# A change to a kernel

A Trainium2 kernel in raw Bass. Each change is traced through the code before it is run; then its result is given, and at the end why.

## The inputs

From the reference program:

~~~python
D_MODEL = 1024
BATCH = 1
SEQ = 256
DEPTH = 2
N_A_LAYERS = DEPTH // 2
N_B_LAYERS = DEPTH - N_A_LAYERS
LRU_WIDTH = D_MODEL * 3 // 2
LRU_BLOCKS = 16
LRU_BLOCK_W = LRU_WIDTH // LRU_BLOCKS
CONV_WIDTH = 4
LRU_C = 8.0
N_Q_HEADS = 16
N_KV_HEADS = 2
GROUP = N_Q_HEADS // N_KV_HEADS
HEAD_DIM = 64
ATT_WIDTH = N_Q_HEADS * HEAD_DIM
WINDOW = 128
BLOCK = 128
EPS = 1e-6
DEPTH_2 = 1
N_HEADS_MOBA = 8
N_HEADS_SB = 8
D_MOBA = N_HEADS_MOBA * HEAD_DIM
D_SB = N_HEADS_SB * HEAD_DIM
MOBA_BLOCK = 256
MOBA_TOP_K = 3
Q_CHUNK = 128
ROPE_THETA = 500000.0
ROPE_DIM = HEAD_DIM // 4
D_FF = 2816
FFN_RES = 0.5
D_IN = 3 * D_MOBA + 3 * D_SB + 2 * D_MODEL
NEG = -1e30
_drawn_inputs = setup_inputs
def setup_inputs(seed=0):
    out = dict(first_inputs(seed))
    for name, value in second_inputs(seed + 1).items():
        if name != "x":
            out[name + "_2"] = value
    return out
def setup_inputs(seed=0):
    import zlib
    import numpy as np
    out = dict(_drawn_inputs(seed))
    spreads = {}
    factors = {'a_norm_g': 5.197,
     'a_gate_r_b': 8.0,
     'a_gate_i_b': 8.0,
     'kv_norm_g': 8.0,
     'k_norm_g': 8.0,
     'b_norm_g': 8.0,
     'q_norm_g': 8.0,
     'sinks': 41.343,
     'ffn1_norm_2': 21.744,
     'mix_norm_2': 21.824,
     'b_gate_2': 200.0,
     'ffn2_norm_2': 23.864}
    for name, (base, spread) in spreads.items():
        noise = np.random.default_rng([zlib.crc32(name.encode()), seed]).standard_normal(out[name].shape)
        drawn = base * np.exp(spread * noise) if base else spread * noise
        out[name] = __import__('jax').numpy.asarray(drawn.astype(out[name].dtype))
    for name, factor in factors.items():
        out[name] = (out[name] * factor).astype(out[name].dtype)
    return out
~~~

## The kernel

This version passes the check below. Parts that the changes do not touch are left out, as marked.

~~~python
from contextlib import ExitStack
import numpy as np
import concourse.bass as bass
from concourse import mybir
F32 = mybir.dt.float32
F32R = mybir.dt.float32r
I32 = mybir.dt.int32
ACT = mybir.ActivationFunctionType
ALU = mybir.AluOpType
AX = mybir.AxisListType
P = 128
T = 256
TB = T // P
D = 1024
KD = D // P
LRU = 1536
LT = LRU // P
LB = 96
LG = 4
CONV = 4
LRU_C = 8.0
HD = 64
NQ = 16
NH = 8
DFF = 2816
FT = DFF // P
EPS = 1e-6
SCALE = HD ** -0.5
FFN_RES = 0.5
SLOPES = [float(np.float32(2.0 ** (-8.0 * (h + 1) / NQ))) for h in range(NQ)]
SC = T + P
BIG = 1e30
TWO_PI = 2.0 * np.pi
ROUND = 1.5 * 2.0 ** 23
TURN_1 = 6.28125
TURN_2 = float(np.float32(np.round((TWO_PI - TURN_1) * 2.0 ** 19) / 2.0 ** 19))
TURN_PARTS = [TURN_1, TURN_2, TWO_PI - TURN_1 - TURN_2]
# ... lines 38 to 47 stand in the diff
def half_of(chunk):
    return 2 * chunk + 2 * sum(h <= 2 * chunk + 2 * g for g, h in enumerate(H_RI))
CONV_W, CONV_B, BR, BI, LAM = 0, 48, 60, 72, 84
ROWS_A = 96
KV_G, B_G, F1_G, MIX_G, F2_G, FIN_G, B_GATE, K_G, Q_G = 0, 8, 16, 24, 32, 40, 48, 64, 65
ROWS_B = 66
ROT = 8
IDENT, TRI, DIST, CMASK, SBMASK, FREQ = 0, 128, 256, 512, 768, 1152
N_CONST = FREQ + ROT
HEAD_ROOT = {5: (0, 1), 6: (2,), 8: (3,)}
HEAD_TURN = {6: (0, 1), 8: (2,), 9: (3,), 11: (4,)}
LAG = 4
MIX_TURN = {5: 0, 6: 1, 9: 2, 10: 3}
MIX_TWO = ((4, 5), (7, 0), (4, 5))
MOBA_FILL = [1] * 12
STICK_FILL = [1, 2, 2, 1, 1, 2, 1, 1, 2, 1, 0, 2, 0]
def fill(counts, first, r):
    return range(first + sum(counts[:r]), first + sum(counts[:r + 1]))
def swa_bank(s):
    return 0 if s == 2 else 4 if s >= 5 else 4 + s % 2
def turn_bank(n):
    return 3 if n == 3 else 6 + n % 2
def score_bank(n):
    return (0, 1, 5, 7)[n % 4] if n < NQ else (0, 1, 2, 3, 0, 1, 6, 7)[n - NQ]
def stick_bank(n):
    return (0, 1, 2, 3, 0, 1, 6, 7)[n]
POOL_SUMS = []
DVE_SUMS = [1, 2, 3, 4]
MERGED = [(0, 1), (1, 1), (2, 2), (4, 2), (6, 2)]
WARM = (8, 3)
TOKEN_BANKS = [(0, 0), (0, 1), (1, 0), (1, 1)]
def ffn_two(n, j, u):
    return ((3, 1), (2, 0))[j][u] if n == 0 and j < 2 else 2 - 2 * (j % 2) + u
# ... lines 81 to 103 left out
def build(nc, I, out):
    ctx = ExitStack()
    with ctx:
        def sb(name, shape, dt=F32):
            return ctx.enter_context(nc.sbuf_tensor(name, shape, dt))
        def sem(name):
            return ctx.enter_context(nc.semaphore(name))
        stage = sb("stage", [P, 2, 2, HALF])
        w_hi = sb("w_hi", [P, RING, HALF], F32R)
        w_lo = sb("w_lo", [P, RING, HALF], F32R)
        gate_st = sb("gate_st", [P, 2, 2, GATE_COLS])
        xres = sb("xres", [P, KD, T])
        acts = sb("acts", [P, 30, 2, T], F32R)
        a_hi, a_lo = acts[:, :, 0, :], acts[:, :, 1, :]
# ... lines 118 to 122 left out
        par_a = sb("par_a", [P, ROWS_A])
        par_b = sb("par_b", [P, ROWS_B])
        con = sb("con", [P, N_CONST])
        ones = sb("ones", [P, P])
        eps = sb("eps", [P, 1])
        pos = sb("pos", [P, TB], I32)
        angle = sb("angle", [P, 3, TB * ROT])
        sink = sb("sink", [P, NQ])
        cosine = sb("cosine", [P, TB, 2 * ROT])
        sine = sb("sine", [P, TB, 2 * ROT])
        half_pi = sb("half_pi", [P, 1])
        q_gain = sb("q_gain", [P, 1])
        lam = sb("lam", [P, 8, LT])
        n_ms = sb("n_ms", [P, TB])
        n_std = sb("n_std", [P, TB])
        n_rstd = sb("n_rstd", [P, TB])
        spread = sb("spread", [P, T])
        fin_gain = sb("fin_gain", [P, D])
        fin_ms, fin_ba = sb("fin_ms", [P, 4]), sb("fin_ba", [P, TB])
        head_sq = sb("head_sq", [P, 5 * 8])
        head_std = sb("head_std", [P, 5 * 8])
        head_inv = sb("head_inv", [P, 5 * 8])
        top = sb("top", [P, 2 * (NQ + NH)])
        ntop = sb("ntop", [P, 2 * (NQ + NH)])
        rsum = sb("rsum", [P, 2 * (NQ + NH)])
        rden = sb("rden", [P, 2 * (NQ + NH)])
        two = [ctx.enter_context(nc.psum_tensor(f"bank{2 * b}", [P, 2, 512], F32)) for b in range(4)]
        bank = [two[b // 2][:, b % 2, :] for b in range(8)]
        def tiles(t, n=1):
            return arena[:, t:t + n, :].rearrange("p t n -> p (t n)")
        flat = arena[:, :, :].rearrange("p t n -> p (t n)")
        SQ, XNF = 24, 32
# ... lines 155 to 161 stand in the diff
        rows_n_in, rows_a_in, rows_b_in = sem("rows_n_in"), sem("rows_a_in"), sem("rows_b_in")
# ... lines 163 to 168 stand in the diff
        std_ready, rstd_ready, rb_ready, rb_sb = sem("std_ready"), sem("rstd_ready"), sem("rb_ready"), sem("rb_sb")
        xn_ready, xh_ready, xl_ready = sem("xn_ready"), sem("xh_ready"), sem("xl_ready")
        xh_second = sem("xh_second")
        par_t, par_ready, lam_e, lam_step, lam_ready = (
            sem(n) for n in ("par_t", "par_ready", "lam_e", "lam_step", "lam_ready"))
        conv_b, conv_s, conv_x, xbh, xbl = sem("conv_b"), sem("conv_s"), sem("conv_x"), sem("xbh"), sem("xbl")
        ri_sig = sem("ri_sig")
        lru_a, lru_t, lru_aa, lru_m, lru_s, lru_bx, lru_b, lru_h, lru_silu = (
            sem(n) for n in ("lru_a", "lru_t", "lru_aa", "lru_m", "lru_s", "lru_bx", "lru_b", "lru_h", "lru_silu"))
        gate_raw, y_f, y_hi, y_lo = sem("gate_raw"), sem("y_f"), sem("y_hi"), sem("y_lo")
        qg_ready, sink_col = sem("qg_ready"), sem("sink_col")
        hn_inv = sem("hn_inv")
        v_raw, tok_raw = sem("v_raw"), sem("tok_raw")
        sq_add, sq_sum, sq_half = sem("sq_add"), sem("sq_sum"), sem("sq_half")
        q_raw, hn_sq, hn_sum, hn_std, hn_tok, hn_turn, hn_done = (
            sem(n) for n in ("q_raw", "hn_sq", "hn_sum", "hn_std", "hn_tok", "hn_turn", "hn_done"))
        bias_ready, s_done, s_max, s_neg, p_exp, den_inv, p_norm, p_last, t_done, t_out, o_done, o_out = (
            sem(n) for n in ("bias_ready", "s_done", "s_max", "s_neg", "p_exp", "den_inv", "p_norm", "p_last",
                             "t_done", "t_out", "o_done", "o_out"))
        ff_g, ff_u, m_val = sem("ff_g"), sem("ff_u"), sem("m_val")
        ff_low, ff_add, down_low = sem("ff_low"), sem("ff_add"), sem("down_low")
        silu_b, gate_up, yb_f, yb_hi, yb_lo = (sem(n) for n in ("silu_b", "gate_up", "yb_f", "yb_hi", "yb_lo"))
        ff_silu, ff_f, ff_hi, ff_lo = sem("ff_silu"), sem("ff_f"), sem("ff_hi"), sem("ff_lo")
        trig_s, trig_r, trig_abs, trig_ready = sem("trig_s"), sem("trig_r"), sem("trig_abs"), sem("trig_ready")
        m_raw, rope_a, rope_done = sem("m_raw"), sem("rope_a"), sem("rope_done")
        rope_turn, rope_out = sem("rope_turn"), sem("rope_out")
        z_done, z_sb, sb_abs, sb_exp, sb_ln, sp_done, c_done, d_done, w_exp = (
            sem(n) for n in ("z_done", "z_sb", "sb_abs", "sb_exp", "sb_ln", "sp_done", "c_done", "d_done", "w_exp"))
        sp_hi, sp_lo, tri_in = sem("sp_hi"), sem("sp_lo"), sem("tri_in")
        ym_hi, ym_lo, g_sig = sem("ym_hi"), sem("ym_lo"), sem("g_sig")
        br_done, mg_a, mg_b, mg_f, mg_hi, mg_lo = (
            sem(n) for n in ("br_done", "mg_a", "mg_b", "mg_f", "mg_hi", "mg_lo"))
        fin_acc, fin_sq, fin_g, fin_bias, fin_std, fin_inv = (
            sem(n) for n in ("fin_acc", "fin_sq", "fin_g", "fin_bias", "fin_std", "fin_inv"))
        fin_gain_in, fin_a, fin_d, out_done = sem("fin_gain_in"), sem("fin_a"), sem("fin_d"), sem("out_done")
        def source(n):
            for g, h in enumerate(H_RI):
                if n in (h, h + 1):
                    return (gate_st, gate_hi)[g // 2][:, g % 2, n - h, :], gate_in[g // 2], 16 * 2 * len(GATE_PIECES)
# ... lines 208 to 213 left out
        def score_buf(n):
            at = 24 * T + n % (LAG + 1) * (SC + 2)
            return flat[:, at:at + SC + 2]
# ... lines 217 to 219 left out
        def prob_t(n):
            after = 24 * T + (LAG + 1) * (SC + 2)
            six = (after, after + SC, 59 * T, 59 * T + SC, 38 * T, 45 * T)
            at = six[n % 6]
            return flat[:, at:at + SC]
# ... lines 225 to 230 left out
        def stick_two(n):
            two_parts = acts[:, 16 + 2 * (n % 2):18 + 2 * (n % 2), :, :].rearrange("p k s t -> p (k s t)")
            return two_parts[:, 0:SC], two_parts[:, SC:2 * SC]
        tri, all_ones = acts[:, 24, 0, 0:P], acts[:, 24, 0, P:T]
# ... lines 235 to 249 left out
        def _(sp):
            xt = I["x"].rearrange("o (b p) d -> p (o b) d", p=P)
            for tb in range(TB):
                sp.dma_start(x_tok[:, tb, :], xt[:, tb, :]).then_inc(x_in[tb], 16)
            def load(chunk, src, first=None):
                n = src.shape[1] // 2
                for h in range(2):
                    if first is not None:
                        sp.wait_ge(w_done, first + h)
                    sp.dma_start(stage[:, chunk % 2, h, :].rearrange("p (b n) -> p b n", b=n),
# ... lines 260 to 265 left out
                return half_of(chunk) + 1
            def stream(chunk, n, view):
                j = 0
                while j < n and chunk + j < C_G + 2:
                    load(chunk + j, view(j), split(chunk + j - 2) if chunk + j >= 2 else None)
                    j += 1
                turns = (n - j) // 2
                if turns > 1:
                    base = split(chunk + j - 2)
                    with sp.Fori(0, turns) as i:
                        for b in range(2):
                            load(chunk + j + b, view(i * 2 + (j + b)), base + 2 * b + i * 4)
                    j += 2 * turns
                for r in range(j, n):
                    load(chunk + r, view(r), split(chunk + r - 2))
            def pairs(chunk, wa, wb):
                base = split(chunk - 2)
                with sp.Fori(0, DFF // T) as i:
                    load(chunk, col(wa, i), base + i * 4)
                    load(chunk + 1, col(wb, i), base + 2 + i * 4)
            def col_pairs(chunk, n, w):
                base = split(chunk - 2)
                with sp.Fori(0, n) as i:
                    for b in range(2):
                        load(chunk + b, w.rearrange("(k p) n -> p k n", p=P)[:, 4 * b:4 * b + 4, bass.ds(i * (2 * T), 2 * T)],
                             base + 2 * b + i * 4)
            w_in, w_out = I["a_w_in"][0], I["a_w_out"][0]
            load(C_X, col(w_in, 0))
            for first, name, n in ((CONV_B, "a_conv_b", LT), (BR, "a_gate_r_b", LT), (BI, "a_gate_i_b", LT),
                                   (LAM, "a_lambda", LT)):
                sp.dma_start(rows_a[first:first + n, :], I[name].rearrange("o (k p) -> (o k) p", p=P))\
                    .then_inc(rows_a_in, 16)
# ... lines 298 to 305 stand in the diff
            stream(C_Q, 8, lambda j: col(I["b_w_in"][0], j))
            stream(C_BO, 4, lambda j: row(I["b_w_out"][0], j))
            pairs(C_F1, I["ffn1_w_gate_2"][0], I["ffn1_w_up_2"][0])
            stream(C_D1, 11, lambda j: row(I["ffn1_w_down_2"][0], j))
            col_pairs(C_MIX, 3, I["w_in_2"][0])
            stream(C_MIX + 6, 14, lambda j: col(I["w_in_2"][0], j + 6))
            stream(C_BR, 2, lambda j: row(I["w_branch_moba_2"][0], j))
            stream(C_BR + 2, 2, lambda j: row(I["w_branch_sb_2"][0], j))
            stream(C_WO, 4, lambda j: row(I["w_out_2"][0], j))
            pairs(C_F2, I["ffn2_w_gate_2"][0], I["ffn2_w_up_2"][0])
            stream(C_D2, 11, lambda j: row(I["ffn2_w_down_2"][0], j))
            o = out.rearrange("o (b p) (h n) -> (o b) h p n", p=P, h=2)
            for q in range(4):
                sp.wait_ge((fin_a, fin_d)[q % 2], q // 2 + 1)
                sp.dma_start(o[q // 2, q % 2], tiles(8 + 2 * q, 2)).then_inc(out_done, 16)
            sp.wait_ge(out_done, 64)
        @block.gpsimd
        def _(pool):
            pool.memset(ones[:, :], 1.0).then_inc(set_done, 1)
# ... lines 325 to 331 stand in the diff
                    blocks = I[name][0].rearrange("(g b) i j -> b i g j", b=4)
                    for b, r, n, p, c in GATE_PIECES:
                        pool.dma_start(place[p:p + n, :, w, c:c + LB], blocks[b, r:r + n, 2 * pair:2 * pair + 2, :])\
                            .then_inc(gate_in[pair], 16)
            for first, name, n in ((F1_G, "ffn1_norm_2", KD), (MIX_G, "mix_norm_2", KD), (F2_G, "ffn2_norm_2", KD),
                                   (B_GATE, "b_gate_2", 2 * KD), (B_G, "b_norm_g", KD)):
                pool.dma_start(rows_b[first:first + n, :], I[name].rearrange("o (k p) -> (o k) p", p=P))\
                    .then_inc(rows_b_in, 16)
            for first, name in ((KV_G, "kv_norm_g"), (FIN_G, "final_norm_2")):
                pool.dma_start(rows_b[first:first + KD, :], I[name].rearrange("(k p) -> k p", p=P))\
                    .then_inc(rows_b_in, 16)
            for h in range(2):
                pool.dma_start(rows_b[K_G:K_G + 1, h * HD:(h + 1) * HD], I["k_norm_g"].rearrange("(o d) -> o d", o=1))\
                    .then_inc(rows_b_in, 16)
                pool.dma_start(rows_b[Q_G:Q_G + 1, h * HD:(h + 1) * HD], I["q_norm_g"]).then_inc(rows_b_in, 16)
            pool.dma_start(con[:, P:N_CONST], I["constants"][:, P:N_CONST]).then_inc(con_in, 16)
# ... lines 348 to 354 stand in the diff
                    .then_inc(lru_bx, 1)
            for g in range(LG):
                pool.wait_ge(lru_a, g + 1)
                pool.wait_ge(lru_bx, g + 1)
                pool.tensor_tensor(tiles(XB + 3 * g, 3), tiles(AA + 3 * g, 3), tiles(AA + 3 * g, 3), ALU.mult)\
                    .then_inc(lru_aa, 1)
            def square_sums(n):
                def plus(a, b, w):
                    pool.tensor_tensor(tiles(SQ + a, w), tiles(SQ + a, w), tiles(SQ + b, w), ALU.add).then_inc(sq_add, 1)
                pool.wait_ge(xl_ready, KD * (n + 2))
                pool.wait_ge(sq_ready, 4 * n)
                done = 3 * POOL_SUMS.index(n)
                plus(0, 2, 2)
                plus(4, 6, 2)
                pool.wait_ge(sq_add, done + 2)
                plus(0, 4, 2)
                pool.wait_ge(sq_add, done + 3)
                pool.tensor_tensor(tiles(SQ), tiles(SQ), tiles(SQ + 1), ALU.add).then_inc(sq_sum, 1)
            def normalise(n):
                pool.wait_ge(den_inv, n + 1)
                for q, s in enumerate(score_parts(n, 0)):
                    pool.tensor_scalar(s, s, rden[:, 2 * n + q:2 * n + q + 1], 1.0, ALU.mult, ALU.mult).then_inc(p_norm, 1)
            def sinks_beside(n):
                s = score_buf(n)
                pool.tensor_copy(s[:, P:P + 1], sink[:, n:n + 1])
                pool.tensor_copy(s[:, SC + 1:SC + 2], sink[:, n:n + 1]).then_inc(sink_col, 1)
            pool.wait_ge(con_in, 16)
            pool.wait_ge(hn_done, 1)
            pool.wait_ge(sink_in, 16)
            for r in range(-3, NQ + 2):
                if 0 <= r + 2 < NQ:
                    sinks_beside(r + 2)
# ... lines 387 to 393 left out
            pool.dma_start(fin_gain[:, :], I["final_norm_2"].rearrange("(o d) -> o d", o=1).to_broadcast([P, D]))\
# ... lines 395 to 402 left out
        def _(pe):
            SPLIT = ((w_hi, a_hi), (w_hi, a_lo), (w_lo, a_hi))
            def passes(dst, slot, c, k, start, stop):
                for n, (w, a) in enumerate(SPLIT):
                    mm = pe.matmul(dst, w[:, slot, c:c + P],
                                   a[:, k, :] if isinstance(k, int) else a[:, bass.ds(k, 1), :],
                                   start=start and n == 0, stop=stop and n == 2, skip_group_check=True)
                return mm
            def by_token(dst, slot, c, n, k, tb, start, stop):
                for i, (w, a) in enumerate(SPLIT):
                    mm = pe.matmul(dst, a[:, k, tb * P:(tb + 1) * P], w[:, slot, c:c + n],
                                   start=start and i == 0, stop=stop and i == 2, skip_group_check=True)
                return mm
            def turn_ahead(k):
# ... lines 417 to 421 left out
                if k == 2:
                    pe.wait_ge(par_ready, 1)
# ... lines 424 to 426 left out
            def col_half(chunk, h, b, first_tile=0, normed=None, ready=None, token=False):
# ... lines 428 to 432 left out
                for kk in range(4):
# ... lines 434 to 441 left out
                    if token:
                        for tb in range(TB):
                            mm = by_token(bank[b][:, tb * T:(tb + 1) * T], half % RING, kk * T, T,
                                          first_tile + k, tb, k == 0 and tb == 0, k == KD - 1)
                        continue
                    for m in range(2):
                        mm = passes(bank[b][:, m * T:(m + 1) * T], half % RING, kk * T + m * P,
                                    first_tile + k, k == 0 and m == 0, k == KD - 1)
                mm.then_inc(ring_free, 1)
            def wide_half(chunk, h, p, normed=None, ready=None):
                half = half_of(chunk) + h
                pe.wait_ge(w_done, half + 1 if ready is None else ready)
                for kk in range(4):
# ... lines 455 to 457 left out
                    for m in range(2):
                        c = kk * T + m * P
                        if k == 0:
                            pe.matmul(two[p][:, m, :], w_hi[:, half % RING, c:c + P], wide(acts[:, k, :, :]),
                                      start=True, stop=False, skip_group_check=True)
                        mm = pe.matmul(two[p][:, m, 0:T], w_lo[:, half % RING, c:c + P], a_hi[:, k, :],
                                       start=False, stop=False, skip_group_check=True)
                        if k:
                            mm = pe.matmul(two[p][:, m, :], w_hi[:, half % RING, c:c + P], wide(acts[:, k, :, :]),
                                           start=False, stop=k == KD - 1, skip_group_check=True)
                mm.then_inc(ring_free, 1)
            def token_piece(chunk, j, banks, normed=None):
                half = half_of(chunk) + j
                pe.wait_ge(w_done, half + 1)
                for kk in range(2):
# ... lines 473 to 475 left out
                    for tb in range(TB):
                        mm = by_token(bank[banks[tb]][:, :], half % RING, kk * 2 * T, 2 * T, k, tb, k == 0, k == KD - 1)
# ... lines 478 to 481 left out
            def row_half(chunk, h, k, acc=(0, 1, 2, 3), first=False, last=None, ready=None, later=None):
                half = half_of(chunk) + h
                pe.wait_ge(w_done, half + 1 if ready is None else ready)
                for m in range(KD):
                    if later is not None and m == KD // 2:
                        pe.wait_ge(*later)
                    mm = passes(bank[acc[m // 2]][:, (m % 2) * T:(m % 2 + 1) * T], half % RING, m * P, k,
                                first and m % 2 == 0, last is not None)
# ... lines 490 to 494 left out
            def row_by_token(half, k, tb, h):
                slot, t, c = half % RING, slice(tb * P, (tb + 1) * P), slice(h * 512, (h + 1) * 512)
                for w, a in ((w_hi, a_lo), (w_lo, a_hi), (w_hi, a_hi)):
                    mm = pe.matmul(token_bank(tb, h)[:, :], a[:, k, t], w[:, slot, c], start=False, stop=w is w_hi and a is a_hi,
                                   skip_group_check=True)
                return mm
            def down_by_token(c_down, first):
                pe.wait_ge(x_ready, 20)
                for tb, h in TOKEN_BANKS:
                    for q in range(4):
                        pe.matmul(token_bank(tb, h)[:, q * P:(q + 1) * P], xres[:, 4 * h + q, tb * P:(tb + 1) * P], ident,
                                  is_transpose=True, start=q == 0, stop=False, skip_group_check=True)
                for c in range(10):
                    pe.wait_ge(ff_lo, first + c + 1)
# ... lines 509 to 514 left out
                pe.wait_ge(ff_lo, first + 11)
# ... lines 516 to 520 left out
            def row_tail(chunk, k, acc=(0, 1, 2, 3), last=None):
                half = half_of(chunk)
                pe.wait_ge(w_done, half + 2)
                for b in range(4):
                    for h in range(2):
                        for m in (2 * b, 2 * b + 1):
                            mm = passes(bank[acc[b]][:, (m % 2) * T:(m % 2 + 1) * T], (half + h) % RING, m * P, k + h,
# ... lines 528 to 532 left out
            def down_unit(half, k, m, start=False, stop=False):
                w, b = slice(m * P, (m + 1) * P), bank[down_bank(m)]
                both = wide(acts[:, k, :, :]) if isinstance(k, int) else acts[:, bass.ds(k, 1), :, :]
                high = a_hi[:, k, :] if isinstance(k, int) else a_hi[:, bass.ds(k, 1), :]
                pe.matmul(b[:, :], w_hi[:, half % RING, w], both, start=start, stop=False, skip_group_check=True)
                return pe.matmul(b[:, 0:T], w_lo[:, half % RING, w], high, start=False, stop=stop, skip_group_check=True)
            def mean_squares(n, b):
                pe.wait_ge(sq_sum, n)
                for tb in range(TB):
                    mm = pe.matmul(bank[b][:, tb:tb + 1], tiles(SQ)[:, tb * P:(tb + 1) * P], ones[:, 0:1],
                                   start=True, stop=True)
                mm.then_inc(ms_ready, 1)
            def roots(n, b):
                pe.wait_ge(rstd_ready, n + 1)
                for tb in range(TB):
                    mm = pe.matmul(bank[b][:, tb * P:(tb + 1) * P], n_rstd[:, tb:tb + 1].to_broadcast([P, P]),
                                   ident, start=True, stop=True)
                mm.then_inc(rb_ready, 1)
            def warm(n):
                for _ in range(n):
                    pe.matmul(bank[4][:, 0:P], ones[:, :], ones[:, :], start=True, stop=True)
            pe.wait_ge(set_done, 1)
            warm(WARM[0])
            pe.wait_ge(id_in, 16)
            pe.wait_ge(rows_n_in, 16)
            pe.transpose(bank[7][:, 0:KD], rows_n[:, :], con[0:KD, IDENT:IDENT + KD]).then_inc(par_t, 1)
            for tb in range(TB):
                pe.wait_ge(x_in[tb], 16)
                for m in range(KD):
                    c = (m % 2) * T + tb * P
                    mm = pe.transpose(bank[m // 2][:, c:c + P], x_tok[:, tb, m * P:(m + 1) * P], ident)
                    if tb == 1 and m % 2:
                        mm.then_inc(acc_done, 1)
            warm(WARM[1])
            turn_ahead(0)
# ... lines 568 to 588 stand in the diff
                    pe.wait_ge(par_ready, 1)
                if c >= 2:
                    pe.wait_ge(conv_x, 2 * (c - 1))
                col_chunk(C_X + c, 4 + c % 2, normed=0)
                if c == 0:
                    pe.wait_ge(rows_a_in, 16 * 5)
                    pe.transpose(bank[7][:, 0:ROWS_A], rows_a[:, :], con[0:ROWS_A, IDENT:IDENT + ROWS_A])\
                        .then_inc(par_t, 1)
                if c == 3:
                    pe.wait_ge(x_ready, 4)
                    gates(0)
            for g in range(1, LG):
                gates(g)
            pe.wait_ge(conv_x, LT)
            for c in range(6):
                if c == 2:
                    pe.wait_ge(ri_sig, 2 * LG)
                if c >= 3:
                    pe.wait_ge(gate_raw, c - 2)
                col_chunk(C_G + c, gate_bank(c))
                if c == 2:
                    pe.wait_ge(rows_b_in, 16 * 11)
                    pe.transpose(bank[6][:, 0:ROWS_B], rows_b[:, :], con[0:ROWS_B, IDENT:IDENT + ROWS_B])\
                        .then_inc(par_t, 1)
            for c in range(5):
                for h in range(2):
                    pe.wait_ge(y_lo, (2 * c + h) // 3 + 1)
                    row_half(C_AO + c, h, 8 + 2 * c + h, first=c == 0 and h == 0)
            pe.wait_ge(y_lo, LG)
            row_tail(C_AO + 5, 18, last=acc_done)
            def head_turn(n):
                pe.wait_ge(hn_tok, n + 1)
# ... lines 621 to 671 left out
            def turn(n):
# ... lines 673 to 681 left out
                for c in range(3):
                    at = c * P + (c > 0)
                    mm = pe.transpose(bank[2 + n % 2][:, c * P:(c + 1) * P], p[:, at:at + P], ident)
                mm.then_inc(t_done, 1)
            def values_of_two(n, o, v, w):
                c = (n // 2 % 2) * T
                for i in range(2):
                    pe.matmul(bank[o][i * HD:(i + 1) * HD, c:c + T], v[i][0], w[i][:, 0:T], start=True, stop=False,
                              skip_group_check=True)
                for i in range(2):
                    pe.matmul(bank[o][i * HD:(i + 1) * HD, c + P:c + T], v[i][1], w[i][:, T:SC], start=False, stop=True,
                              skip_group_check=True).then_inc(o_done, 1)
            def gated_out(c, h):
# ... lines 695 to 698 left out
                row_half(C_BO + c, h, 8 + 2 * c + h, acc=(0, 1, 4, 5), first=c == 0 and h == 0,
# ... lines 700 to 703 left out
            for g in range(6):
# ... lines 705 to 712 left out
                if g >= 2:
                    first = 4 * g - 8
                    pe.wait_ge(t_out, first + 4)
# ... lines 716 to 719 left out
                    kv = first // 8 * HD
                    v = [vt[:, tb * P + kv:tb * P + kv + HD] for tb in range(TB)]
                    for n in (first, first + 2):
# ... lines 723 to 741 left out
            def ffn(n, c_pair, c_down, normed):
                first = n * (FT // 2)
                def pair(j, i=0, normed=None):
# ... lines 745 to 758 left out
                pair(0, normed=normed)
                pair(1)
                pair(2)
                with pe.Fori(0, (FT // 2 - 3) // 2) as i:
                    pair(3, i)
                    pair(4, i)
                if n == 1:
                    down_by_token(c_down, first)
# ... lines 767 to 775 left out
                for part in ((4, 5, 6, 7), (0, 1, 2, 3)):
                    if part[0] == 0:
                        pe.wait_ge(ff_add, FT)
                    for h in range(2):
                        for m in part:
                            mm = down_unit(base + h, 8 + h, m, start=h == 0)
                        if part[0] == 0:
# ... lines 783 to 802 left out
            VALUES = (4, 5, 10, 11)
            def mix_half(j):
# ... lines 805 to 814 left out
                if h == 0 and c >= 9:
                    p = c - 2
                    before = sum(v < p for v in VALUES)
                    if p in VALUES:
                        pe.wait_ge(m_val, before + 1)
                    else:
                        pe.wait_ge(m_raw, p - before + 1)
# ... lines 822 to 863 left out
            for r in range(NH + 5):
# ... lines 865 to 881 left out
                if 2 <= r < NH + 2:
# ... lines 883 to 891 left out
                    pe.matmul(sums[:, 0:SC], tri, sp_h, start=True, stop=False, skip_group_check=True)
                    pe.matmul(sums[:, P:T], all_ones, sp_h[:, T:SC], start=False, stop=False, skip_group_check=True)
                    pe.wait_ge(sp_lo, n + 1)
                    pe.matmul(sums[:, 0:SC], tri, sp_l, start=False, stop=False, skip_group_check=True)
                    pe.matmul(sums[:, P:T], all_ones, sp_l[:, T:SC], start=False, stop=True, skip_group_check=True)\
# ... lines 897 to 901 left out
                    pe.wait_ge(ym_lo, h // 4 + 1)
                    pe.wait_ge(z_sb, NH)
                    for a in (h, h + 2):
                        values_of_two(a, 6 + h // 4,
                                      [[v[:, tb * 512 + i * HD:tb * 512 + (i + 1) * HD] for tb in range(TB)]
                                       for i in (a, a + 1)], [stick_z(a), stick_z(a + 1)])
                for j in fill(STICK_FILL, 24, r):
                    mix_half(j)
            pe.wait_ge(d_done, NH)
            for c in range(2):
                for h in range(2):
                    row_half(C_BR + c, h, 8 + 2 * c + h, first=c == 0 and h == 0, last=br_done if c and h else None)
            pe.wait_ge(m_raw, 16)
            pe.wait_ge(ym_lo, 4)
            for c in range(2):
                for h in range(2):
                    row_half(C_BR + 2 + c, h, 12 + 2 * c + h, acc=(4, 5, 6, 7), first=c == 0 and h == 0,
                             last=br_done if c and h else None)
            pe.wait_ge(mg_a, 4)
            for c in range(3):
                for h in range(2):
                    pe.wait_ge(mg_lo, sum(t <= 2 * c + h for t, _ in MERGED))
                    row_half(C_WO + c, h, 16 + 2 * c + h, first=c == 0 and h == 0)
            pe.wait_ge(mg_lo, len(MERGED))
            row_tail(C_WO + 3, 22, last=acc_done)
            ffn(1, C_F2, C_D2, normed=5)
        @block.scalar
        def _(act):
            def f(out_, in_, func, **kw):
                return nc.scalar.activation(out_, in_, func, **kw)
            def hi(n, i=0, step=0):
                if n >= half_of(C_END):
# ... lines 934 to 939 stand in the diff
            def root(n):
                act.wait_ge(ms_ready, TB + n)
                f(n_std[:, :], bank[{2: 6, 4: 4}.get(n, 2)][:, 0:TB], ACT.Sqrt, scale=1.0 / D, bias=eps[:, 0:1])\
                    .then_inc(std_ready, 1)
            def gained_hi(s, dst, k):
                f(a_hi[:, dst + k, :], xres[:, k, :], ACT.Identity, scale=GAINS[s][:, k:k + 1])\
                    .then_inc(xh_second if s == 2 else xh_ready, 1)
            def norm(n, half, sets):
                act.preload_act_table(ACT.Sqrt)
                for h in range(2):
                    hi(half + h)
                def squares(b):
                    f(tiles(SQ + 2 * b, 2), wide(xres[:, 2 * b:2 * b + 2, :]), ACT.Square).then_inc(sq_ready, 1)
                for b in range(4):
                    act.wait_ge(x_ready, 4 * n + b + 1)
                    for k in (2 * b, 2 * b + 1):
                        gained_hi(*sets[0], k)
                    if b == (1 if n == 3 else 3):
                        hi(half + 2)
                    if n == 3:
                        if b in (0, 2):
                            squares(b // 2)
                    elif len(sets) == 1:
                        squares(b)
                    elif b:
                        for k in (2 * b - 2, 2 * b - 1):
                            gained_hi(*sets[1], k)
                if len(sets) > 1:
                    gained_hi(*sets[1], KD - 2)
                    gained_hi(*sets[1], KD - 1)
                hi(half + 3)
                if n == 3:
# ... lines 972 to 977 left out
            act.dma_start(ident, I["constants"][:, IDENT:IDENT + P]).then_inc(id_in, 16)
            act.dma_start(rows_n[:, :], I["a_norm_g"].rearrange("o (k p) -> (o k) p", p=P)).then_inc(rows_n_in, 16)
# ... lines 980 to 983 left out
            act.wait_ge(set_done, 2)
# ... lines 985 to 996 left out
            f(w_hi[:, 0, 0:2 * T], stage[:, 0, 0, 0:2 * T], ACT.Copy).then_inc(w_first_hi, 1)
            act.wait_ge(rstd_ready, 1)
            rooted_x(1)
            act.wait_ge(par_ready, 1)
            normalised_hi(0)
            f(w_hi[:, 0, 2 * T:HALF], stage[:, 0, 0, 2 * T:HALF], ACT.Copy).then_inc(hi_done, 1)
# ... lines 1003 to 1020 left out
            gate_end = {H_RI[g] + 1: g for g in range(LG)}
            for n in range(half_of(C_G)):
# ... lines 1023 to 1031 left out
                if n in x_end:
                    c = x_end[n]
                    if c == 0:
                        act.wait_ge(par_ready, 2)
# ... lines 1036 to 1045 left out
                if n in gate_end:
                    g = gate_end[n]
                    for q in range(6):
# ... lines 1049 to 1052 left out
                        if q % 3 == 2:
                            y.then_inc(ri_sig, 1)
            def decay(g):
                act.wait_ge(ri_sig, 2 * g + 1)
                for m in range(3):
                    t = 3 * g + m
                    s = f(tiles(AA + t), tiles(RR + t), ACT.Exp, scale=lam[:, 7, t:t + 1])
# ... lines 1060 to 1068 left out
            for g in range(LG):
# ... lines 1070 to 1155 left out
            def softmax_exp(n, sinks):
# ... lines 1157 to 1159 left out
                for q, s in enumerate(score_parts(n, sinks)):
                    at = slice(2 * n + q, 2 * n + q + 1)
                    e = f(s, s, ACT.Exp, bias=ntop[:, at], accum_out=rsum[:, at])
# ... lines 1163 to 1210 left out
            def ffn(n, c_pair, c_down):
                first, base = n * (FT // 2), half_of(c_pair) + 4
                def pair(j, i=0):
# ... lines 1214 to 1229 left out
                    act.wait_ge(ff_g, first + j + 1 + i * 2)
# ... lines 1231 to 1236 left out
                    act.wait_ge(ff_f, first + j + 1 + i * 2)
                    f(a_hi[:, bass.ds(i * 4 + (8 + 2 * j), 2) if j >= 3 else slice(8 + 2 * j, 10 + 2 * j), :],
                      each(tiles(44 + 2 * (j % 2), 2)), ACT.Copy).then_inc(ff_hi, 1)
                for j in range(3):
                    pair(j)
                with act.Fori(0, (FT // 2 - 3) // 2) as i:
                    pair(3, i)
                    pair(4, i)
# ... lines 1245 to 1262 left out
            def mix_values(c):
# ... lines 1264 to 1269 left out
                for tb in range(TB):
                    at = 20 * T + tb * 512 + (c % 2) * T
                    v = f(flat[:, at:at + T], bank[4 + c % 2][:, tb * T:(tb + 1) * T], ACT.Identity,
# ... lines 1273 to 1332 left out
            for i, (t, n) in enumerate(MERGED):
# ... lines 1334 to 1367 left out
        def _(dve):
            def lo(n, i=0, step=0):
# ... lines 1370 to 1374 left out
                dve.tensor_tensor(w_lo[:, n % RING, 0:w], src, w_hi[:, n % RING, 0:w].bitcast(F32), ALU.subtract)\
                    .then_inc(w_done, 1)
            def low(dst, src, n):
                return dve.tensor_tensor(a_lo[:, dst:dst + n, :], each(src), a_hi[:, dst:dst + n, :].bitcast(F32), ALU.subtract)
# ... lines 1379 to 1398 left out
            def gained_lo(s, dst, k):
# ... lines 1400 to 1403 left out
                dve.scalar_tensor_tensor(a_lo[:, dst + k, :], xres[:, k, :], GAINS[s][:, k:k + 1],
                                         a_hi[:, dst + k, :].bitcast(F32), ALU.mult, ALU.subtract).then_inc(xl_ready, 1)
# ... lines 1406 to 1441 left out
            dve.tensor_copy(par_n[:, :], bank[7][:, 0:KD]).then_inc(par_ready, 1)
# ... lines 1443 to 1449 left out
            dve.wait_ge(par_ready, 1)
# ... lines 1451 to 1461 left out
            dve.tensor_tensor(w_lo[:, 0, 0:2 * T], stage[:, 0, 0, 0:2 * T], w_hi[:, 0, 0:2 * T].bitcast(F32), ALU.subtract)\
# ... lines 1463 to 1468 left out
            dve.tensor_tensor(w_lo[:, 0, 2 * T:HALF], stage[:, 0, 0, 2 * T:HALF], w_hi[:, 0, 2 * T:HALF].bitcast(F32),
# ... lines 1470 to 1477 left out
            dve.tensor_copy(par_a[:, :], bank[7][:, 0:ROWS_A]).then_inc(par_ready, 1)
            dve.wait_ge(par_ready, 2)
            lo(3)
            def xb_lo(c):
                dve.wait_ge(xbh, c + 1)
                low(8 + 2 * c, tiles(XB + 2 * c, 2), 2).then_inc(xbl, 1)
# ... lines 1484 to 1546 left out
            def lru_scan(t):
                dve.wait_ge(lru_b, t // 3 + 1)
                dve.wait_ge(lru_a, t // 3 + 1)
                s = dve.tensor_tensor_scan(tiles(XB + t), tiles(AA + t), tiles(II + t), 0.0, ALU.mult, ALU.add)
# ... lines 1551 to 1613 left out
            dve.tensor_copy(par_b[:, :], bank[6][:, 0:ROWS_B]).then_inc(par_ready, 1)
            dve.wait_ge(par_ready, 3)
# ... lines 1616 to 1659 left out
            def masked_max(n, bias, floor):
# ... lines 1661 to 1664 left out
                for q, (c, w) in enumerate(((0, P), (P, T))):
# ... lines 1666 to 1691 left out
            def normalise_last(n):
                dve.wait_ge(den_inv, n + 1)
                for q, s in enumerate(score_parts(n, 0)):
# ... lines 1695 to 1748 left out
            def angles():
# ... lines 1750 to 1762 left out
                for part in TURN_PARTS:
                    step(dve.scalar_tensor_tensor(r, turns, -part, r, ALU.mult, ALU.add))
                dve.tensor_scalar(r, r, -PI_LOW, PI_LOW, ALU.max, ALU.min).then_inc(trig_r, 1)
            def ffn(n, c_pair, c_down):
                first, base = n * (FT // 2), half_of(c_pair) + 4
                def pair(j, i=0):
# ... lines 1769 to 1800 left out
                    dve.wait_ge(ff_silu, first + j + 1 + i * 2)
                    dve.wait_ge(ff_u, first + j + 1 + i * 2)
# ... lines 1803 to 1805 left out
                    dve.wait_ge(ff_hi, first + j + 1 + i * 2)
                    if j < 3:
                        low(8 + 2 * j, hid, 2).then_inc(ff_lo, 1)
                    else:
                        at = bass.ds(i * 4 + (8 + 2 * j), 2)
                        dve.tensor_tensor(a_lo[:, at, :], each(hid), a_hi[:, at, :].bitcast(F32), ALU.subtract)\
                            .then_inc(ff_lo, 1)
                for j in range(3):
                    pair(j)
                with dve.Fori(0, (FT // 2 - 3) // 2) as i:
                    pair(3, i)
                    pair(4, i)
# ... lines 1818 to 2002 left out
_INS = ["x", "a_norm_g", "a_w_in", "a_conv_w", "a_conv_b", "a_gate_r_w", "a_gate_r_b", "a_gate_i_w", "a_gate_i_b",
# ... lines 2004 to 2021 left out
~~~

## The check

Each version is built for the chip and then run in the instruction-level simulator with its race detector on. The run must end, and the outputs must be finite and agree with the reference within bounds. A version can fail by a data race, a semaphore race, a deadlock, NaN or inf, wrong values, a read of memory that it has not written, or a refusal by the build. The simulator fills memory that was never written with NaN and refuses most reads of bytes that still belong to an earlier tile.

## Change 1, to the kernel above

~~~diff
--- before.py
+++ after.py
@@ -38,10 +38,16 @@
 PI_LOW = float(np.nextafter(np.float32(np.pi), np.float32(0)))
 HALF = 4 * T
 RING = 4
-GATE_COLS = 896
-GATE_TILES = [(0, 0, 0), (1, 0, 256), (0, 1, 128), (1, 1, 384), (2, 1, 640), (1, 2, 512), (2, 2, 768)]
-GATE_PIECES = [(0, 0, 96, 0, 0), (1, 0, 32, 96, 96), (1, 32, 64, 0, 256 + 96),
-               (2, 0, 64, 64, 256 + 192), (2, 64, 32, 0, 640 + 64), (3, 0, 96, 32, 640 + 160)]
+GATE_COLS = 768
+GATE_MAIN, GATE_REST = [0, 512, 256], [384, 128, 640]
+GATE_PIECES = [(0, 0, 96, 0, 0), (1, 0, 32, 96, 96), (1, 32, 64, 0, 384 + 96),
+               (2, 0, 64, 64, 512 + 64), (2, 64, 32, 0, 128 + 64), (3, 0, 96, 32, 256 + 32)]
+GATE_AGAIN = [(1, 32, 64, 64, 384 + 96, 0, 32), (1, 0, 32, 64, 128, 32, 64),
+              (2, 64, 32, 32, 128 + 64, 0, 64), (2, 0, 64, 0, 640, 64, 32)]
+STACK = [[(0, 0, 64, 0, 1, 0), (2, 64, 64, 0, 1, 64), (1, 0, 32, 0, 2, 0), (1, 96, 32, 0, 0, 96)],
+         [(0, 64, 64, 1, 1, 0), (2, 0, 64, 1, 1, 64)],
+         [(1, 32, 32, 1, 2, 0), (1, 64, 32, 1, 0, 96)]]
+STACKED = sum(len(part) for part in STACK)
 C_X, C_G, C_AO, C_KV, C_Q, C_BG, C_BO, C_F1, C_D1 = 0, 6, 12, 18, 19, 23, 27, 31, 53
 C_MIX, C_BR, C_WO, C_F2, C_D2, C_END = 64, 84, 88, 92, 114, 125
 H_RI = [8, 14, 16, 18]
@@ -155,7 +161,10 @@
         x_tok = tiles(12, 8).rearrange("p (b d) -> p b d", b=TB)
         x_rst = tiles(XNF, 8).rearrange("p (b d) -> p b d", b=TB)
         XB, GATE, RR, II, AA = 0, 12, 24, 36, 48
-        gate_hi = tiles(AA, 14).rearrange("p (g w n) -> p g w n", g=2, w=2)
+        gate_hi = tiles(AA, 12).rearrange("p (g w n) -> p g w n", g=2, w=2)
+        def stacked(g, m):
+            n = 3 * g + m
+            return acts[:, 20 + n // 2, n % 2, :]
         x_in, con_in = [sem(f"x_in{tb}") for tb in range(TB)], sem("con_in")
         xs_a, xs_d, xt_done, w_first, w_first_hi, ms_part = (
             sem(n) for n in ("xs_a", "xs_d", "xt_done", "w_first", "w_first_hi", "ms_part"))
@@ -163,6 +172,7 @@
         pos_in, sink_in, id_in = sem("pos_in"), sem("sink_in"), sem("id_in")
         stage_in = [sem(f"stage_in{q}") for q in range(4)]
         gate_in = [sem("gate_in0"), sem("gate_in1")]
+        gate_two, stack_done = [sem("gate_two0"), sem("gate_two1")], sem("stack_done")
         set_done = sem("set_done")
         hi_done, w_done, ring_free = sem("hi_done"), sem("w_done"), sem("ring_free")
         acc_done, x_ready, sq_ready, ms_ready = sem("acc_done"), sem("x_ready"), sem("sq_ready"), sem("ms_ready")
@@ -298,8 +308,17 @@
             sp.dma_start(rows_a[CONV_W:CONV_W + CONV * LT, :],
                          I["a_conv_w"].rearrange("o c (k p) -> (o c k) p", p=P)).then_inc(rows_a_in, 16)
             load(C_X + 1, col(w_in, 1))
+            def gate_again(pair):
+                sp.wait_ge(set_done, 4 + pair)
+                for w, name in enumerate(("a_gate_r_w", "a_gate_i_w")):
+                    blocks = I[name][0].rearrange("(g b) i j -> b i g j", b=4)
+                    for b, r, n, p, c, j0, jn in GATE_AGAIN:
+                        sp.dma_start((gate_st, gate_hi)[pair][p:p + n, :, w, c:c + jn],
+                                     blocks[b, r:r + n, 2 * pair:2 * pair + 2, j0:j0 + jn]).then_inc(gate_two[pair], 16)
             for j in range(2, 6):
                 load(C_X + j, col(w_in, j), split(C_X + j - 2))
+                if j < 4:
+                    gate_again(j - 2)
             stream(C_G, 6, lambda j: col(w_in, j + 6))
             stream(C_AO, 6, lambda j: row(w_out, j))
             stream(C_KV, 1, lambda j: col(I["w_kv"], j))
@@ -325,7 +344,7 @@
             pool.memset(eps[:, :], EPS).then_inc(set_done, 1)
             pool.memset(half_pi[:, :], float(np.pi / 2)).then_inc(set_done, 1)
             pool.memset(gate_st[:, :, :, :], 0.0).then_inc(set_done, 1)
-            pool.memset(tiles(AA, 14), 0.0).then_inc(set_done, 1)
+            pool.memset(tiles(AA, 12), 0.0).then_inc(set_done, 1)
             for pair, place in enumerate((gate_st, gate_hi)):
                 pool.wait_ge(set_done, 4 + pair)
                 for w, name in enumerate(("a_gate_r_w", "a_gate_i_w")):
@@ -348,7 +367,17 @@
             pool.dma_start(pos[:, :], I["positions_2"].rearrange("o (b p) -> p (o b)", p=P),
                            allow_slow_non_contiguous=True).then_inc(pos_in, 16)
             pool.dma_start(sink[:, :], I["sinks"].to_broadcast([P, NQ])).then_inc(sink_in, 16)
-            pool.wait_ge(xbl, 6)
+            for g in range(LG):
+                pool.wait_ge(xbl, (3 * g + 2) // 2 + 1)
+                before = STACKED * g
+                for group in STACK:
+                    if before:
+                        pool.wait_ge(stack_done, before)
+                    for m, p, n, part, k, at in group:
+                        pool.tensor_copy(stacked(g, m)[p:p + n, :], acts[at:at + n, 8 + 3 * g + k, part, :].bitcast(F32))\
+                            .then_inc(stack_done, 1)
+                    before += len(group)
+            pool.wait_ge(stack_done, STACKED * LG)
             for g in range(LG):
                 pool.wait_ge(ri_sig, 2 * g + 2)
                 pool.tensor_tensor(tiles(II + 3 * g, 3), tiles(II + 3 * g, 3), tiles(XB + 3 * g, 3), ALU.mult)\
@@ -568,21 +597,29 @@
             turn_ahead(1)
             def gates(g):
                 banks = ((0, 1, 2), (3, 6, 7))[g % 2]
+                pe.wait_ge(xbl, (3 * g + 2) // 2 + 1)
+                if g == 1:
+                    pe.wait_ge(par_ready, 2)
+                if g >= 2:
+                    pe.wait_ge(ri_sig, 2 * (g - 1))
+                def place(w, m):
+                    q = 3 * w + m
+                    return bank[banks[q // 2]][:, (q % 2) * T:(q % 2 + 1) * T], q % 2 == 0
                 for w in range(2):
                     half = H_RI[g] + w
                     pe.wait_ge(w_done, half + 1)
-                    if w == 0:
-                        pe.wait_ge(xbl, (3 * g + 2) // 2 + 1)
-                        if g == 1:
-                            pe.wait_ge(par_ready, 2)
-                        if g >= 2:
-                            pe.wait_ge(ri_sig, 2 * (g - 1))
-                    done = [0, 0, 0]
-                    for k, m, c in GATE_TILES:
-                        q = 3 * w + m
-                        done[m] += 1
-                        mm = passes(bank[banks[q // 2]][:, (q % 2) * T:(q % 2 + 1) * T], half % RING, c, 8 + 3 * g + k,
-                                    done[m] == 1 and q % 2 == 0, done[m] == (2, 3, 2)[m])
+                    for m, c in enumerate(GATE_MAIN):
+                        dst, first = place(w, m)
+                        passes(dst, half % RING, c, 8 + 3 * g + m, first, False)
+                pe.wait_ge(stack_done, STACKED * (g + 1))
+                for w in range(2):
+                    half = H_RI[g] + w
+                    for m, c in enumerate(GATE_REST):
+                        dst, _ = place(w, m)
+                        pe.matmul(dst, w_hi[:, half % RING, c:c + P], stacked(g, m), start=False, stop=False,
+                                  skip_group_check=True)
+                        mm = pe.matmul(dst, w_lo[:, half % RING, c:c + P], stacked(g, m), start=False, stop=True,
+                                       skip_group_check=True)
                     mm.then_inc(ring_free, 1)
             for c in range(6):
                 if c == 1:
@@ -934,6 +971,9 @@
                     return
                 src, landed, count = source(n)
                 act.wait_ge(landed, count + i * (16 * step // 4))
+                for g, h in enumerate(H_RI):
+                    if n in (h, h + 1):
+                        act.wait_ge(gate_two[g // 2], 16 * 2 * len(GATE_AGAIN))
                 if n >= RING:
                     act.wait_ge(ring_free, n - RING + 1 + i * step)
                 f(w_hi[:, n % RING, 0:src.shape[-1]], src, ACT.Copy).then_inc(hi_done, 1)
~~~

### Trace

1. Hunks in order.
- Constants: `GATE_COLS` 896 to 768; `GATE_MAIN`, `GATE_REST`, `GATE_AGAIN`, `STACK`; `STACKED` = 4+2+2 = 8.
- `gate_hi` becomes 12 tiles; `stacked(g, m)` is `acts[:, 20 + n // 2, n % 2, :]`, tiles 20 to 25, float32r.
- New semaphores `gate_two[0..1]`, `stack_done`.
- SP: `gate_again` issues 8 more DMAs per pair after loads j = 2 and 3.
- Pool memset shrinks to 12 tiles.
- Pool: `wait_ge(xbl, 6)` replaced by 32 partition-shifting copies into `stacked`.
- PE `gates`: three main `passes` per half, then two rest matmuls per tile; `ring_free` moves to the rest loop.
- ACT `hi` waits on `gate_two` for gate halves.

2. Does the weight layout hold the right blocks? A group is 4 blocks of 96 = 3 tiles of 128.
- Main m=0 (columns 0 to 128, input k0): block 0 rows 0:96 at partitions 0:96, columns 0:96. Block 1 rows 0:32 at partitions 96:128, columns 96:192. Its outputs j 0:32 fall inside the window. Correct.
- Main m=1 (512 to 640, input k1): block 1 rows 32:96 at columns 480:576, so 512:576 holds j 32:96 on partitions 0:64. Block 2 rows 0:64 at partitions 64:128, columns 576:672, so j 0:64 lie in the window. Correct.
- Main m=2 (256 to 384, input k2): block 2 rows 64:96 at columns 192:288, so j 64:96 lie at 256:288 on partitions 0:32. Block 3 at partitions 32:128, columns 288:384. Correct.

3. Do the rest windows match `STACK`? Entries are (m, p, n, part, k, at).
- m=0, columns 384:512: partitions 0:64, columns 480:512 hold block 1 rows 32:96, j 0:32. `GATE_AGAIN[0]` repeats them on partitions 64:128. Stack: k1[0:64] hi at 0:64, lo at 64:128. Both halves meet the same weights.
- m=1, columns 128:256: partitions 96:128 hold block 1 rows 0:32, j 32:96 at 128:192; partitions 0:32 hold block 2 rows 64:96, j 0:64 at 192:256. The repeats put block 1 on 64:96 and block 2 on 32:64. Stack: k2 hi at 0:32, k2 lo at 32:64, k0[96:128] lo at 64:96, hi at 96:128. All four match.
- m=2, columns 640:768: partitions 64:128, columns 640:672 hold block 2 rows 0:64, j 64:96; the repeat is on 0:64. Stack: k1[64:128] hi at 64:128, lo at 0:64. Matches.
- All 128 partitions of each stacked tile are written. `w_hi` plus `w_lo` against hi and lo gives all four products. The layout is right.

4. Do the repeated DMAs overlap the Pool DMAs? Repeats cover partitions 64:128 x 480:512, 64:96 x 128:192, 32:64 x 192:256, 0:64 x 640:672. The pieces on those columns use 0:64, 96:128, 0:32 and 64:128. Disjoint. `sp.wait_ge(set_done, 4 + pair)` is the count Pool itself waits for before its own gate DMAs, and memsets four and five are the two zero fills. Count: 2 x 4 DMAs x 16 = 128 = `16 * 2 * len(GATE_AGAIN)`. DVE `lo` reads the same source; its waits (lines 1370 to 1374) are left out, though it must follow `hi` to read `w_hi`.

5. PSUM flags. q = 0..5 go two to a bank; `first` is true for even q only. The order q0, q1, ..., q5 puts the start before the odd group of each bank. The Trainium skill, "PSUM — Partial Sum Buffer", states that a start clears the written bits of the bank and later groups on disjoint columns overwrite where bits are clear. Rest matmuls carry `start=False` and add. No later start hits these banks within the group, so the sums hold.

6. Is `ring_free` still counted in half order? H_RI = [8, 14, 16, 18]. PE now needs both halves h and h+1 before freeing h. `hi(n)` waits for `ring_free` n-3, so `hi(9)` needs halves 0 to 5 freed and `hi(15)` halves to 11; none depends on the group itself. Increments stay one per half, in order 8, 9, then 10 to 13, then 14 to 19. The first increment comes after the main passes of both halves and the rest of half h, the last readers of that slot. Matmuls complete in program order.

7. Deadlock through Pool? Group 0 needs `xbl` 2 (chunks 0, 1); `gates(0)` runs after `col_chunk` c = 3. Groups 1, 2, 3 need `xbl` 3, 5, 6. Pool copies wait only on `xbl` and their own count. `xbl` 3 to 6 depend on ACT and DVE order around `gate_end`, lines that are left out; PE carried the same `xbl` waits before, and the copies add no wait on `ri_sig`. SP: `gate_again(0)` follows load 2 and needs only `set_done`; `hi(8)` comes after chunk 3's halves, whose load follows `gate_again(0)` directly. No cycle appears.

8. `stack_done` as a semaphore. Pool waits for 4, 6, 8, 12, ..., 32, each time with exactly that many increments issued, so each value means all earlier copies finished. PE waits for 8, 16, 24, 32, which are among those totals; increment 9 cannot be issued before 8 is reached. Each wait has one meaning.

9. Reuse of acts tiles 20 to 25. Gate inputs are tiles 8 to 19, not overlapping. Before the copies no printed line touches 20 to 25. Afterwards `tri` in tile 24 and FFN tiles 8 to 29 are written far later, behind long chains through `ri_sig` and `acc_done`. The removed `wait_ge(xbl, 6)` returns as the g = 3 wait, (9+2)//2+1 = 6, ahead of the write to `XB`. The copies read `a_hi` and `a_lo`; `xbl` follows `xbh` in `xb_lo`, so both are written. Their later overwrite by y follows `lru_bx`, which follows `wait_ge(stack_done, 32)`.

10. Operand legality of the copies. Both sides are SBUF. Ranges: out 0:64 from 0:64, 64:128 from 64:128, 0:32, 96:128 unshifted; out 64:128 from 0:64; out 0:64 from 64:128; out 32:64 from 0:32; out 64:96 from 96:128. All starts are multiples of 32, and no 64-wide range starts at 32 or 96. The Trainium skill, "GPSIMD Engine Reference", says each core works on its own 16 partitions for ordinary compute and warns that consecutive Pool instructions are not ordered; the copies write disjoint bytes and read none of each other's output. Whether a shifted copy on Pool is refused, the Trainium skill does not say. The output is float32r with an F32 input, the same form as ACT's and DVE's writes to `a_hi` and `a_lo`; the values are already rounded, so the copy keeps them. Whether Pool may write float32r stays open as well. The rest matmuls have float32r on both operands, with 128 x 256 outputs inside one bank.

11. Weighing. Layout, counts, banks and waits close on printed lines. The open risks are a build refusal of the shifted float32r Pool copy, then a race hidden in unprinted lines. The riskiest new access is PE reading `stacked(g, m)`, closed by `pe.wait_ge(stack_done, STACKED * (g + 1))`. The forecast is a pass.

Verdict before the run: it passes the check (chance of passing: 66 in 100).

### Result

The version failed with a data race.

~~~text
RaceCondition: Serialization hazard (Pool instruction with Q7 core 2 reading SBUF partitions 96-111 then Pool instruction with Q7 core 0 reading SBUF partitions 96-111): the earlier instruction is Pool instruction #49 and engine Pool is only synchronized with Pool instructions through #9 when the current instruction issues; two Q7 cores both reading, or both writing, the same 16 SBUF partitions at the same time can corrupt data and hang the Pool engine (seen on trn2 hardware). Make the Pool engine wait for the earlier instruction's completion before it issues the current one.
Earlier instruction:
I-682 :  PL TensorCopy out=[dt.float32r@acts_set+993792:[[15360, 64], [1, 256]]] in=[dt.float32@acts_set+987648:[[15360, 64], [1, 256]]]  update:S[stack_done]++1
Current instruction:
I-684 :  PL TensorCopy out=[dt.float32r@acts_set+1485056:[[15360, 32], [1, 256]]] in=[dt.float32@acts_set+1478656:[[15360, 32], [1, 256]]]  update:S[stack_done]++1
~~~

## Trying a fix

The message names two Pool copies. I-682 starts at acts partition 64 for 64 rows, so its Q7 core 2 serves 96-111. I-684 starts at 96 for 32 rows, so its core 0 serves 96-111. They are `(2, 64, 64, 0, 1, 64)` and `(1, 96, 32, 0, 0, 96)` in the first group of `STACK`, which the change added. `wait_ge(stack_done, before)` stands only between groups, so nothing orders them. Their outputs clash in the same way. A repair must put a completion wait between these two. Moving the second entry to the last group supplies it: there the writes start at 32, 64 and 96, each 32 rows and disjoint, and both reads at 96 start at 96, hence use equal cores. The middle group writes from 64 for 64 rows and would clash. The other printed pairs are clean.

~~~diff
--- before.py
+++ after.py
@@ -45,7 +45,7 @@
 GATE_AGAIN = [(1, 32, 64, 64, 384 + 96, 0, 32), (1, 0, 32, 64, 128, 32, 64),
               (2, 64, 32, 32, 128 + 64, 0, 64), (2, 0, 64, 0, 640, 64, 32)]
-STACK = [[(0, 0, 64, 0, 1, 0), (2, 64, 64, 0, 1, 64), (1, 0, 32, 0, 2, 0), (1, 96, 32, 0, 0, 96)],
+STACK = [[(0, 0, 64, 0, 1, 0), (2, 64, 64, 0, 1, 64), (1, 0, 32, 0, 2, 0)],
          [(0, 64, 64, 1, 1, 0), (2, 0, 64, 1, 1, 64)],
-         [(1, 32, 32, 1, 2, 0), (1, 64, 32, 1, 0, 96)]]
+         [(1, 32, 32, 1, 2, 0), (1, 64, 32, 1, 0, 96), (1, 96, 32, 0, 0, 96)]]
 STACKED = sum(len(part) for part in STACK)
 C_X, C_G, C_AO, C_KV, C_Q, C_BG, C_BO, C_F1, C_D1 = 0, 6, 12, 18, 19, 23, 27, 31, 53
~~~

The groups now hold 3, 2 and 3 copies, so `STACKED` stays 8 and the Pool waits become 3, 5 and 8 within each `g`. The waits of `pe` for 8, 16, 24 and 32 keep their meaning. Inside every group, any shared 16 partitions belong to the same core for reads and for writes, and all eight copies still cover the same bytes. The remaining risk is a second fault behind this one, in left-out ACT or DVE lines or in the values. Chance of passing: 82 in 100.

The patched version passed the check.

The run confirms that moving the entry removes the reported hazard and that the counts and values still hold; the patched version was not run on a chip. The patch cures the fault and keeps all 32 copies and every wait. It gives up one overlap: in each `g` the moved copy now waits for the five copies of the first two groups. The try says that a repair must put a completion wait between the two copies; that is too strict. The 64-row copy could also be split into two of 32 rows, from 64 and from 96, so that core 0 serves 96-111 in both instructions, with the counts raised to match; that version was not run.

## Why change 1 failed

The deciding rule comes from the message: two Q7 cores must not both read, or both write, the same 16 partitions at once. Cores count from each copy's start partition, and the Trainium skill, "GPSIMD Engine Reference", states that consecutive Pool instructions are no barrier between them. Before the change, the Pool multiplies at this place covered whole tiles from partition 0, so each partition kept its core. The message reports corruption and hangs seen on trn2.

The trace in hindsight. Step 10 went wrong. It cited the warning on consecutive Pool instructions, then closed with "the copies write disjoint bytes and read none of each other's output". That compares bytes only. It took a partition to belong to one core whatever the start of the copy, and never compared partition ranges within a group. Its own list held 64:128 and 96:128: overlapping partitions with different starts. The waits between groups, whose bytes are equally disjoint, were a hint that the ordering of these copies concerns partitions. Step 8 counted the waits 4, 6, 8 correctly but did not ask what stays unordered inside a group of four.

Step 11 ranked a build refusal of the shifted float32r Pool copy first; the patched version has the same copies and builds. Its claim that the waits "close on printed lines" was false, and the race was not in unprinted lines: both copies and the missing wait stand in the printed diff. It also named the PE read of `stacked(g, m)` as the riskiest new access, though that read is ordered and the unordered Pool pair is the one that failed. Step 1 also calls all 32 copies partition-shifting, while the four of the first group of `STACK` keep their partitions. The layout of steps 2 and 3 and the totals of step 8 hold on recount.

To carry over. For Pool compute instructions with no completion wait between them, compare the partition ranges and start partitions of their operands as well as bytes, also where one of them covers a whole tile. Two that both read, or both write, the same 16 partitions through different cores, because their operands start at different partitions, need a wait for the earlier one's completion or an explicit drain of the Pool engine between them, or operands arranged so that the same core serves those partitions.
